# A change to a kernel

A Trainium2 kernel in Tile. Each change is traced through the code before it is run; then its result is given, and at the end why.

## The inputs

From the reference program:

~~~python
D_MODEL = 2048
BATCH = 1
SEQ = 256
DEPTH = 2
DEC_BATCH = 8
DEC_SEQ = 8
PAST_LEN = 2048
PAGE_SIZE = 128
GLA_HEADS = 4
GLA_KEY_DIM = D_MODEL // 2
GLA_VAL_DIM = D_MODEL
GLA_HEAD_K = GLA_KEY_DIM // GLA_HEADS
GLA_HEAD_V = GLA_VAL_DIM // GLA_HEADS
GLA_GATE_RANK = 16
GLA_GATE_TAU = 16.0
GLA_CHUNK = 64
GLA_IN_WIDTH = 2 * GLA_KEY_DIM + 2 * GLA_VAL_DIM + GLA_GATE_RANK
SG_WIDTH = D_MODEL
SG_GROUPS = 8
SG_GROUP_DIM = SG_WIDTH // SG_GROUPS
SG_CHUNK = 128
D_FF = 4 * D_MODEL
N_MIXERS = 2
N_GLA = (DEPTH + 1) // 2
N_SG = DEPTH // 2
DEEPNORM_ALPHA = (2.0 * DEPTH) ** 0.25
DEEPNORM_BETA = (8.0 * DEPTH) ** -0.25
LN_EPS = 1e-5
HEAD_NORM_EPS = 1e-6
kernel_name = "gla_gmlp_hybrid_deepnorm_step"
_drawn_inputs = setup_inputs
def setup_inputs(seed: int = 0) -> dict:
    key = jax.random.key(seed)
    ks = jax.random.split(key, 24)
    nrm = lambda k, shape, s: jax.random.normal(k, shape, jnp.float32) * s
    return {
        "x_prompt": nrm(ks[0], (BATCH, SEQ, D_MODEL), 1.0),
        "x_sample": nrm(ks[1], (DEC_BATCH, DEC_SEQ, D_MODEL), 1.0),
        "state_gla": nrm(ks[2], (N_GLA, DEC_BATCH, GLA_HEADS, GLA_HEAD_K, GLA_HEAD_V), 1.0),
        "gla_w_in": nrm(ks[3], (N_GLA, D_MODEL, GLA_IN_WIDTH), D_MODEL ** -0.5),
        "gla_w_gate": nrm(ks[4], (N_GLA, GLA_GATE_RANK, GLA_KEY_DIM), GLA_GATE_RANK ** -0.5),
        "gla_b_gate": nrm(ks[5], (N_GLA, GLA_KEY_DIM), 0.1),
        "gla_norm_g": 1.0 + nrm(ks[6], (N_GLA, GLA_HEADS, GLA_HEAD_V), 0.02),
        "gla_w_out": nrm(ks[7], (N_GLA, GLA_VAL_DIM, D_MODEL), GLA_VAL_DIM ** -0.5 * DEEPNORM_BETA),
        "sg_w_in": nrm(ks[8], (N_SG, D_MODEL, 2 * SG_WIDTH), D_MODEL ** -0.5),
        "sg_b_in": nrm(ks[9], (N_SG, 2 * SG_WIDTH), 0.02),
        "sg_v_norm_g": 1.0 + nrm(ks[10], (N_SG, SG_WIDTH), 0.02),
        "sg_v_norm_b": nrm(ks[11], (N_SG, SG_WIDTH), 0.02),
        "sg_w_spatial": nrm(ks[12], (N_SG, SG_GROUPS, SG_CHUNK, SG_CHUNK), SG_CHUNK ** -0.5),
        "sg_b_spatial": 1.0 + nrm(ks[13], (N_SG, SG_GROUPS, SG_CHUNK), 0.02),
        "sg_w_out": nrm(ks[14], (N_SG, SG_WIDTH, D_MODEL), SG_WIDTH ** -0.5 * DEEPNORM_BETA),
        "mlp_w1": nrm(ks[15], (DEPTH, D_MODEL, D_FF), D_MODEL ** -0.5),
        "mlp_w2": nrm(ks[16], (DEPTH, D_FF, D_MODEL), D_FF ** -0.5 * DEEPNORM_BETA),
        "ln1_g": 1.0 + nrm(ks[17], (DEPTH, D_MODEL), 0.02),
        "ln1_b": nrm(ks[18], (DEPTH, D_MODEL), 0.02),
        "ln2_g": 1.0 + nrm(ks[19], (DEPTH, D_MODEL), 0.02),
        "ln2_b": nrm(ks[20], (DEPTH, D_MODEL), 0.02),
    }
def setup_inputs(seed=0):
    import zlib
    import numpy as np
    out = dict(_drawn_inputs(seed))
    spreads = {}
    factors = {'gla_norm_g': 22.099, 'sg_v_norm_g': 8.079, 'sg_v_norm_b': 8.262, 'sg_b_spatial': 26.13}
    for name, (base, spread) in spreads.items():
        noise = np.random.default_rng([zlib.crc32(name.encode()), seed]).standard_normal(out[name].shape)
        drawn = base * np.exp(spread * noise) if base else spread * noise
        out[name] = __import__('jax').numpy.asarray(drawn.astype(out[name].dtype))
    for name, factor in factors.items():
        out[name] = (out[name] * factor).astype(out[name].dtype)
    return out
~~~

## The kernel

This version passes the check below.

~~~python
from contextlib import ExitStack
import concourse.bass as bass
import concourse.tile as tile
from concourse import mybir
from concourse._compat import with_exitstack
from concourse.masks import make_identity
F32 = mybir.dt.float32
F32R = mybir.dt.float32r
I32 = mybir.dt.int32
AF = mybir.ActivationFunctionType
ALU = mybir.AluOpType
AX = mybir.AxisListType
P = 128
D = 2048
KT = D // P
TP = 256
DB, DS = 8, 8
T = TP + DB * DS
TW = T + 2
H = 4
DK, DV = 256, 512
CH = 64
NCH = TP // CH
ALPHA = (2.0 * 2) ** 0.25
LN_EPS = 1e-5
HEAD_EPS = 1e-6
TAU = 16.0
UK = 4
UN = 256
NU = KT // UK
WARM = 9
LINE = 64
BIG = KT * T + LINE
V_BG, V_NG = 0, 8
V_L1G, V_L1B, V_L2G, V_L2B = 24, 56, 88, 120
V_SB, V_SG, V_SBB = 152, 184, 200
V_N = 216
class Ring:
    def __init__(self, pool, tag):
        self.pool, self.tag, self.gap = pool, tag, False
    def part(self, p, name):
        t = self.pool.tile([P, UK, UN], F32R, tag=p + self.tag, name=name)
        if not self.gap:
            self.pool.tile([P, LINE // 4], F32, tag="gap", name=name + "_gap", bufs=1)
            self.gap = True
        return t
class Side:
    def __init__(self, steps, units):
        self.steps, self.units = list(steps), units
    def __call__(self):
        n = -(-len(self.steps) // max(self.units, 1))
        self.units -= 1
        for _ in range(n):
            self.steps.pop(0)()
    def flush(self):
        while self.steps:
            self.steps.pop(0)()
@with_exitstack
def step_kernel(ctx: ExitStack, tc: tile.TileContext, A):
    nc = tc.nc
    uid = [0]
    def nm(s):
        uid[0] += 1
        return f"{s}_{uid[0]}"
    cp = ctx.enter_context(tc.tile_pool(name="cp", bufs=1))
    big = ctx.enter_context(tc.tile_pool(name="big", bufs=1))
    wraw = ctx.enter_context(tc.tile_pool(name="wraw", bufs=3))
    wa = ctx.enter_context(tc.tile_pool(name="wa", bufs=4))
    mm = ctx.enter_context(tc.tile_pool(name="mm", bufs=4, space=bass.MemoryType.PSUM))
    gls = ExitStack()
    gl = gls.enter_context(tc.tile_pool(name="gl", bufs=4, space=bass.MemoryType.PSUM))
    mx = None
    rings = [Ring(wa, "a")]
    turn = [0]
    banks = [0]
    units = [0]
    def mmtile(n=T):
        if mx is not None:
            banks[0] = (banks[0] + 1) % 6
        return (mx if banks[0] > 3 else mm).tile([P, n], F32, tag="mm", name=nm("mm"), padded_shape=[P, 512])
    def gltile(n=512):
        return gl.tile([P, n], F32, tag="gl", name=nm("gl"), padded_shape=[P, 512])
    vec = cp.tile([P, V_N], F32, tag="vec", name="vec")
    nc.gpsimd.dma_start(vec[:], A["vec"])
    ident = cp.tile([P, P], F32, tag="ident", name="ident")
    make_identity(nc, ident[:])
    ones = cp.tile([P, P], F32, tag="ones", name="ones")
    nc.vector.memset(ones[:], 1.0)
    ones_r = cp.tile([P, P], F32R, tag="ones_r", name="ones_r")
    nc.vector.memset(ones_r[:].bitcast(F32), 1.0)
    eps_l = cp.tile([P, 1], F32, tag="epsl", name="eps_l")
    nc.vector.memset(eps_l[:], LN_EPS)
    eps_h = cp.tile([P, 1], F32, tag="epsh", name="eps_h")
    nc.vector.memset(eps_h[:], HEAD_EPS)
    cp.tile([P, LINE - 8], F32, tag="fill", name="fill")
    def col(c):
        return vec[:, c : c + 1]
    def unit(w, row0, q, col0, ring):
        raw = wraw.tile([P, UK, UN], F32, tag="raw", name=nm("raw"))
        src = w[row0 // (UK * P) + q, col0 // UN]
        hi = ring.part("h", nm("wh"))
        lo = ring.part("l", nm("wl"))
        units[0] += 1
        step = 2 if units[0] <= 2 else UK
        for k in range(0, UK, step):
            nc.sync.dma_start(raw[:, k : k + step, :], src[:, k : k + step, :])
        step = 1 if units[0] == 1 else step
        for k in range(0, UK, step):
            ks = slice(k, k + step)
            if units[0] == 1:
                before_unit(k)
            nc.scalar.copy(hi[:, ks, :], raw[:, ks, :])
            nc.vector.tensor_sub(lo[:, ks, :], raw[:, ks, :], hi[:, ks, :].bitcast(F32))
        return hi, lo
    def warm_up():
        ps = gltile(P)
        for _ in range(WARM):
            nc.tensor.matmul(ps[:], ones[:], ones[:], start=True, stop=True)
    def next_ring():
        turn[0] += 1
        return rings[turn[0] % len(rings)]
    def mm3(ps, wh, wl, kk, n, rh, rl, k, c0, cn, first, last):
        s = slice(n * P, (n + 1) * P)
        x_h, x_l = rh[:, k, c0 : c0 + cn], rl[:, k, c0 : c0 + cn]
        nc.tensor.matmul(ps, wl[:, kk, s], x_h, start=first, stop=False)
        nc.tensor.matmul(ps, wh[:, kk, s], x_l, start=False, stop=False)
        nc.tensor.matmul(ps, wh[:, kk, s], x_h, start=False, stop=last)
    def group(w, row0, cols, rh, rl, evict, side=None, width=T, before=None):
        ps = [mmtile(width) for _ in range(2 * len(cols))]
        for q in range(NU):
            if before is not None:
                before(q)
            for i, c in enumerate(cols):
                wh, wl = unit(w, row0, q, c, next_ring())
                for n in range(2):
                    for kk in range(UK):
                        k = q * UK + kk
                        mm3(ps[2 * i + n][:], wh, wl, kk, n, rh, rl, k, 0, width, k == 0, k == KT - 1)
                if side is not None:
                    side()
        for n in range(2 * len(cols)):
            evict(n, ps[n])
    def rsqrt(out, src, scale, eps, eps_t, pool):
        w = pool.tile([P, T], F32, tag="nw", name=nm("nw"), bufs=1)
        y = pool.tile([P, T], F32, tag="ny", name=nm("ny"), bufs=1)
        nc.scalar.activation(y[:], src, AF.Abs_reciprocal_sqrt, bias=eps_t[:], scale=scale)
        nc.vector.tensor_scalar(w[:], src, -0.5 * scale, -0.5 * eps, op0=ALU.mult, op1=ALU.add)
        nc.vector.tensor_mul(w[:], w[:], y[:])
        nc.vector.tensor_mul(w[:], w[:], y[:])
        nc.vector.scalar_tensor_tensor(out, w[:], 1.5, y[:], op0=ALU.add, op1=ALU.mult)
    lp = l2 = z = None
    w_in = A["gla_w_in"]
    C_Q, C_K, C_V, C_R = 0, H * DK, 2 * H * DK, 2 * H * DK + H * DV
    def bigtile(tag, dt, name, width=T):
        t = (lp if tag == "b1" else big).tile([P, BIG], dt, tag=tag, name=nm(name))
        start = LINE // 2 if width == T else 0
        return t[:, start : start + KT * width].rearrange("p (k t) -> p k t", t=width)
    def parts(pair, name, width=T):
        return bigtile(pair + "0", F32R, name + "h", width), bigtile(pair + "1", F32R, name + "l", width)
    xh, xl = parts("a", "x")
    o_all = bigtile("b0", F32, "o_all")
    gst = ExitStack()
    gp = gst.enter_context(tc.tile_pool(name="gp", bufs=1))
    g2 = gst.enter_context(tc.tile_pool(name="g2", bufs=2))
    g3 = gst.enter_context(tc.tile_pool(name="g3", bufs=4))
    xT = A["xT"].rearrange("(k p) t -> p k t", p=P)
    def x_in(q):
        raws = []
        for k in range(4 * q, 4 * q + 4, 2):
            raw = g3.tile([P, 2, DV], F32, tag="st", name=nm("xr"))
            (nc.sync if q else nc.scalar).dma_start(raw[:, :, 0:T], xT[:, k : k + 2, :])
            raws.append(raw)
        return raws
    def x_parts(ks, xr):
        nc.scalar.copy(xh[:, ks, 0:T], xr)
        nc.vector.tensor_sub(xl[:, ks, 0:T], xr, xh[:, ks, 0:T].bitcast(F32))
    def load_x(q):
        for i, raw in enumerate(x_in(q)):
            x_parts(slice(4 * q + 2 * i, 4 * q + 2 * i + 2), raw[:, :, 0:T])
    first_x = x_in(0)
    def before_unit(k):
        x_parts(slice(k, k + 1), first_x[k // 2][:, k % 2 : k % 2 + 1, 0:T])
    smask = gp.tile([P, T], F32, tag="smask", name="smask")
    nc.vector.memset(smask[:], 1.0)
    nc.vector.memset(smask[:, 0:TP:CH], 0.0)
    nc.vector.memset(smask[:, TP:T:DS], 0.0)
    W0, W1 = TP, TP - P
    mf = gp.tile([P, DV], F32, tag="kip", name="mf")[:, 0 : W0 + W1]
    nc.gpsimd.memset(mf, 1.0)
    for c0, w in ((0, W0), (W0, W1)):
        nc.gpsimd.affine_select(out=mf[:, c0 : c0 + w], in_=mf[:, c0 : c0 + w], compare_op=ALU.is_ge, fill=0.0,
                                base=0, pattern=[[1, w]], channel_multiplier=-1)
    mask_p = gp.tile([P, W0 + W1], I32, tag="maskp", name="mask_p")
    nc.vector.tensor_copy(mask_p[:], mf)
    ms2 = []
    for c in range(2):
        m = gp.tile([P, 4, DS], F32, tag=f"ms{c}", name=f"ms{c}")
        nc.gpsimd.memset(m[:], 1.0)
        nc.gpsimd.affine_select(out=m[:], in_=m[:], compare_op=ALU.is_ge, fill=0.0, base=-DS * c,
                                pattern=[[-32, 4], [0, DS]], channel_multiplier=1)
        nc.gpsimd.affine_select(out=m[:], in_=m[:], compare_op=ALU.is_ge, fill=0.0, base=DS * c,
                                pattern=[[32, 4], [1, DS]], channel_multiplier=-1)
        ms2.append(m)
    nc.vector.tensor_add(ms2[0][:], ms2[0][:], ms2[1][:])
    mask_s = gp.tile([P, 4, DS], I32, tag="masks", name="mask_s")
    nc.vector.tensor_copy(mask_s[:], ms2[0][:])
    scp = gp.tile([P, W0 + W1], F32, tag="scp", name="scp")
    nc.gpsimd.memset(scp[:], 0.0)
    scs = gp.tile([P, 2, 32], F32, tag="scs", name="scs")
    nc.gpsimd.memset(scs[:], 0.0)
    scst = gp.tile([P, 2, P], F32R, tag="scst", name="scst")
    nc.gpsimd.memset(scst[:].bitcast(F32), 0.0)
    QW = P + DS
    qm = gp.tile([P, 2, DB * QW], F32R, tag="qm", name="qm")
    nc.gpsimd.memset(qm[:].bitcast(F32), 0.0)
    fac = gp.tile([P, 2, 9], F32, tag="fac", name="fac")
    nc.vector.memset(fac[:], 1.0)
    kz = gp.tile([P, 4, 2, 2, P], F32R, tag="kz", name="kz")
    nc.gpsimd.memset(kz[:].bitcast(F32), 0.0)
    glow = gp.tile([96, T], F32R, tag="glow", name="glow")
    wgr = gp.tile([P, 2, TP], F32, tag="sq", name="wgr")[:, 0, :].rearrange("p (k n) -> p k n", n=16)
    wg2 = gp.tile([96, H * DK], F32R, tag="wg2", name="wg2")
    def load_gates():
        nc.sync.dma_start(wgr, A["gla_w_low"])
        wgr2 = gp.tile([P, 4, DV], F32, tag="vtp", name="wgr2")[:].rearrange("p a b -> p (a b)")[:, 0 : H * DK]
        for i in range(6):
            nc.sync.dma_start(wgr2[16 * i : 16 * (i + 1), :], A["gla_w_gate"])
        nc.scalar.copy(wg2[:], wgr2[0:96])
        nc.vector.tensor_sub(wg2[64:96, :], wgr2[64:96], wg2[64:96, :].bitcast(F32))
    def low_gate():
        wgp = []
        for i in range(2):
            t = g3.tile([P, 2, DV], F32R, tag="st", name=nm("wgp"))
            v = t[:].rearrange("p a (b c) -> p (a b) c", c=P)
            nc.vector.memset(t[:].bitcast(F32), 0.0)
            ks = slice(8 * i, 8 * i + 8)
            v3 = v[:, :, 0:96].rearrange("p k (c h n) -> p k c h n", c=3, h=2)
            w3 = wgr[:, ks, :].unsqueeze(2).to_broadcast([P, 8, 3, 16])
            nc.scalar.copy(v3[:, :, :, 0, :], w3)
            nc.vector.tensor_sub(v3[:, :, :, 1, :], w3, v3[:, :, :, 0, :].bitcast(F32))
            wgp.append(v)
        ps = gltile(T)
        for k in range(KT):
            lhs = wgp[k // 8][:, k % 8, :]
            nc.tensor.matmul(ps[:], lhs, xl[:, k, 0:T], start=(k == 0), stop=False)
            nc.tensor.matmul(ps[:], lhs, xh[:, k, 0:T], start=False, stop=(k == KT - 1))
        nc.scalar.copy(glow[:], ps[0:96, :])
        nc.vector.tensor_sub(glow[32:64, :], ps[32:64, :], glow[32:64, :].bitcast(F32))
    S0 = A["state"]
    SO = A["o_state_s"]
    def bc4(ap):
        return ap.rearrange("p (b o t) -> p b o t", b=DB, o=1)
    def pairs(t):
        return t[:].rearrange("p (a v f) -> p a v f", a=2, v=2)
    def chunks(ap):
        return ap.rearrange("p (n w) -> p n w", w=CH)
    def gather(dst, blk, q, queue=nc.gpsimd):
        n = blk.shape[1] // P
        src = blk.rearrange("p (n q f) -> p n q f", q=4, f=32)
        out = dst.rearrange("p (n i f) -> p n i f", i=4, f=32)
        for i in range(4):
            queue.dma_start(out[32 * q : 32 * (q + 1), :, i, :], src[32 * i : 32 * (i + 1), :, q, :])
    class Head:
        def __init__(hd, h):
            hd.h = h
            hd.eb, hd.ei, hd.ee = {}, {}, {}
        def tiles(hd):
            hd.qd = gp.tile([P, 2, T], F32, tag="qd", name=nm("qd"))
            hd.qx = gp.tile([P, 2, 5 * CH], F32, tag="qx", name=nm("qx"))
            hd.kip = gp.tile([P, 2, TP], F32, tag="kip", name=nm("kip"))
            hd.kte = gp.tile([P, 2, T], F32, tag="kte", name=nm("kte"))
            hd.kis = gp.tile([P, 2, DB, 4, DS], F32, tag="kis", name=nm("kis"))
            hd.ktp = gp.tile([P, 2, 2, P], F32, tag="ktp", name=nm("ktp"))
            hd.va = gp.tile([P, 2, 2, 2, 2, P], F32, tag="vtp", name=nm("va"))
        def vt_prompt(hd, vt, blk):
            return hd.va[:, vt // 2, 0, vt % 2, blk, :]
        def v_prompt(hd, blk):
            return hd.va[:, :, 0, :, blk, :]
        def v_sample(hd, g):
            return hd.va[:, :, 1, :, g, :].bitcast(F32R)
        def gate_logits(hd):
            hd.dec = g2.tile([P, 2, NCH + DB], F32, tag="dec", name=nm("dec"))
            for kt in range(2):
                hd.eb[kt] = g2.tile([P, T], F32, tag="eb", name=nm("eb"))
                hd.ei[kt] = g2.tile([P, T], F32, tag="ei", name=nm("ei"))
                f = 2 * hd.h + kt
                ps = gltile(T)
                nc.tensor.matmul(ps[:], wg2[:, f * P : (f + 1) * P], glow[:], start=True, stop=True)
                nc.scalar.activation(hd.eb[kt][:], ps[:], AF.Abs, bias=col(V_BG + f))
                nc.vector.tensor_scalar(hd.ei[kt][:], ps[:], col(V_BG + f), 0.0, op0=ALU.add, op1=ALU.min)
            for kt in range(2):
                nc.scalar.activation(hd.eb[kt][:], hd.eb[kt][:], AF.Exp, scale=-1.0)
        def gate_sums(hd):
            for kt in range(2):
                b = g = hd.eb[kt]
                mn = hd.ei[kt]
                hd.ee[kt] = ee = g2.tile([P, T], F32, tag="ee", name=nm("ee"))
                nc.scalar.activation(g[:], g[:], AF.Ln, bias=1.0)
                nc.vector.tensor_sub(mn[:], mn[:], g[:])
                nc.vector.tensor_tensor_scan(b[:], smask[:], mn[:], 0.0, op0=ALU.mult, op1=ALU.add)
                for c0, n, w in ((0, NCH, CH), (TP, DB, DS)):
                    v = b[:, c0 : c0 + n * w].rearrange("p (n w) -> p n w", w=w)
                    nc.vector.tensor_sub(
                        ee[:, c0 : c0 + n * w].rearrange("p (n w) -> p n w", w=w),
                        v[:, :, w - 1 : w].to_broadcast([P, n, w]),
                        v,
                    )
        def gate_decays(hd):
            for kt in range(2):
                eb, ei, ee = hd.eb[kt], hd.ei[kt], hd.ee[kt]
                nc.scalar.activation(ei[:], eb[:], AF.Exp, scale=-1.0 / TAU)
                nc.scalar.activation(eb[:], eb[:], AF.Exp, scale=1.0 / TAU)
                nc.scalar.activation(ee[:], ee[:], AF.Exp, scale=1.0 / TAU)
                nc.vector.tensor_copy(hd.dec[:, kt, 0:NCH], eb[:, CH - 1 : TP : CH])
                nc.vector.tensor_copy(hd.dec[:, kt, NCH:], eb[:, TP + DS - 1 : T : DS])
            hd.factors()
        def factors(hd):
            d1, d2, d3 = (hd.dec[:, :, c : c + 1] for c in (1, 2, 3))
            nc.vector.tensor_copy(fac[:, :, 1:2], d1)
            nc.vector.tensor_mul(fac[:, :, 2:3], d1, d2)
            nc.vector.tensor_copy(fac[:, :, 4:5], d2)
            nc.vector.tensor_copy(fac[:, :, 7:8], d3)
            nc.vector.tensor_mul(fac[:, :, 6:7], d2, d3)
            nc.vector.tensor_mul(fac[:, :, 5:6], fac[:, :, 2:3], d3)
        def blocks(hd, pool, tag):
            return pool.tile([P, 4, TP], F32, tag=tag, name=nm("blk"))
        def ev_k(hd, kt, ps):
            ei, ee = hd.ei[kt], hd.ee[kt]
            kte = hd.kte[:, kt, :]
            nc.vector.tensor_mul(kte, ps[:], ee[:])
            nc.vector.tensor_mul(hd.kip[:, kt, :], ps[:, 0:TP], ei[:, 0:TP])
            nc.vector.tensor_mul(
                hd.kis[:, kt],
                bc4(ps[:, TP:T]).to_broadcast([P, DB, 4, DS]),
                bc4(ei[:, TP:T]).to_broadcast([P, DB, 4, DS]),
            )
            kend = g2.tile([P, TP], F32, tag="vfm", name=nm("kend"), bufs=1)
            nc.vector.tensor_mul(chunks(kend[:]), chunks(kte[:, 0:TP]),
                                 fac[:, kt, 5:9].unsqueeze(2).to_broadcast([P, NCH, CH]))
            kst = g2.tile([P, DB, 4, DS], F32, tag="vst", name=nm("kst"))
            two = [P, DB, 2, DS]
            hi = kst[:, :, 0:2, :]
            nc.scalar.copy(hi.bitcast(F32R), bc4(kte[:, TP:T]).to_broadcast(two))
            nc.vector.tensor_sub(kst[:, :, 2:4, :], bc4(kte[:, TP:T]).to_broadcast(two), hi)
            if kt == 0:
                hd.kb = hd.blocks(gp, "blk")
            nc.vector.transpose(hd.kb[:, kt, :], kend[:])
            nc.vector.transpose(hd.kb[:, 2 + kt, :], kst[:].rearrange("p b c t -> p (b c t)"))
            if kt == 1:
                for q in range(4):
                    hd.gather_kz(q)
        def gather_kz(hd, q):
            kb = hd.kb[:].rearrange("p a b -> p (a b)")
            gather(kz[:, q].bitcast(F32).rearrange("p k b f -> p (k b f)"), kb[:, 2 * TP :], q, nc.gpsimd)
        def gather_k(hd, q):
            kb = hd.kb[:].rearrange("p a b -> p (a b)")
            gather(hd.ktp[:].rearrange("p k b f -> p (k b f)"), kb[:, 0 : 2 * TP], q, nc.sync if hd.h == H - 1 else nc.gpsimd)
        def ev_q(hd, kt, ps):
            qd = hd.qd[:, kt, :]
            nc.vector.scalar_tensor_tensor(qd, ps[:], DK ** -0.5, hd.eb[kt][:], op0=ALU.mult, op1=ALU.mult)
            qx = chunks(hd.qx[:, kt, :])
            for c0, n in ((0, 3), (3, 2)):
                nc.vector.tensor_mul(qx[:, c0 : c0 + n, :], chunks(qd[:, (NCH - n) * CH : TP]),
                                     fac[:, kt, c0 : c0 + n].unsqueeze(2).to_broadcast([P, n, CH]))
            qs = qd[:, TP:T].rearrange("p (b t) -> p b t", t=DS)
            qv = qm[:, kt, :].rearrange("p (b w) -> p b w", w=QW)
            nc.scalar.copy(qv[:, :, 0:DS], qs)
            nc.vector.tensor_sub(qv[:, :, DB * DS : DB * DS + DS], qs, qv[:, :, 0:DS].bitcast(F32))
        def ev_v(hd, vt, ps):
            if vt % 2 == 0:
                hd.vb[vt // 2] = hd.blocks(*((g3, "st") if vt else (gp, "blk")))
            vb = hd.vb[vt // 2]
            nc.vector.transpose(vb[:, vt % 2, :], ps[:, 0:TP])
            vst = g2.tile([P, DB, 4, DS], F32, tag="vst", name=nm("vst"))
            two = [P, DB, 2, DS]
            hi = vst[:, :, 0::2, :]
            nc.scalar.copy(hi.bitcast(F32R), bc4(ps[:, TP:T]).to_broadcast(two))
            nc.vector.tensor_sub(vst[:, :, 1::2, :], bc4(ps[:, TP:T]).to_broadcast(two), hi)
            hd.vst.append(vst)
            if vt % 2:
                for v in range(2):
                    nc.vector.transpose(vb[:, 2 + v, :], hd.vst.pop(0)[:].rearrange("p b c t -> p (b c t)"))
        def gather_v(hd, i):
            for q in range(4):
                gather(hd.va[:, i].rearrange("p c v b f -> p (c v b f)"),
                          hd.vb[i][:].rearrange("p a b -> p (a b)"), q)
        def project_kq(hd, side):
            h = hd.h
            def ev(n, ps):
                if n == 0:
                    side.flush()
                (hd.ev_k if n < 2 else hd.ev_q)(n % 2, ps)
            group(w_in, 0, (C_K + h * DK, C_Q + h * DK), xh, xl, ev, side)
        def project_v(hd, side):
            c = C_V + hd.h * DV
            hd.vb, hd.vst = {}, []
            def ev(n, ps):
                if n == 2:
                    if hd.h:
                        side.flush()
                    hd.tiles()
                    hd.gather_v(0)
                hd.ev_v(n, ps)
                if n == 3:
                    hd.gather_v(1)
            if hd.h == 0:
                group(w_in, 0, (c, c + UN), xh, xl, ev, side)
            else:
                for v0 in (0, 2):
                    group(w_in, 0, (c + v0 * P,), xh, xl, lambda n, ps, v0=v0: ev(v0 + n, ps), side)
        def project_r(hd, side):
            hd.sr = []
            def ev(n, ps):
                sr = g2.tile([P, T], F32, tag="sr", name=nm("sr"), bufs=4)
                nc.scalar.activation(sr[:], ps[:], AF.Silu)
                hd.sr.append(sr)
            for v0 in (0, 2):
                group(w_in, 0, (C_R + hd.h * DV + v0 * P,), xh, xl, ev, side)
        def weigh(hd):
            for n in range(4):
                f = 4 * hd.h + n
                o = o_all[:, f, 0:T]
                nc.vector.scalar_tensor_tensor(o, o, col(V_NG + f), hd.sr[n][:], op0=ALU.mult, op1=ALU.mult)
        def finish(hd):
            for n in range(4):
                o = o_all[:, 4 * hd.h + n, 0:T]
                nc.vector.tensor_mul(o, o, hd.rs[:])
        def prompt_scores(hd):
            pc = gltile(W0 + W1)
            for kt in range(2):
                for c in range(NCH):
                    rows = slice((c % 2) * CH, (c % 2 + 1) * CH)
                    d0 = c * CH if c < 2 else W0 + (c - 2) * CH
                    nc.tensor.matmul(pc[rows, d0 : d0 + CH], hd.kip[:, kt, c * CH : (c + 1) * CH],
                                     hd.qd[:, kt, c * CH : (c + 1) * CH], start=(kt == 0 and c < 2),
                                     stop=(kt == 1 and c == NCH - 1))
                    if c < NCH - 1:
                        w = (NCH - 1 - c) * CH
                        rhs = hd.qd[:, kt, TP - CH : TP] if c == 2 else hd.qx[:, kt, 3 * CH * c : 3 * CH * c + w]
                        nc.tensor.matmul(pc[rows, d0 + CH : d0 + CH + w], hd.kte[:, kt, c * CH : (c + 1) * CH], rhs,
                                         start=False, stop=(kt == 1 and c == 2))
            for r0, a, b in ((0, 0, W0 + W1), (CH, CH, W0), (CH, W0 + CH, W0 + W1)):
                rows = slice(r0, r0 + CH)
                nc.vector.copy_predicated(scp[rows, a:b], mask_p[rows, a:b], pc[rows, a:b])
        def prompt_o(hd, i):
            h = hd.h
            if i == 0:
                hd.s1 = gp.tile([P, T], F32, tag="s1", name=nm("s1"))
            s1 = hd.s1
            po = gltile()
            pv = po[:].rearrange("p (v t) -> p v t", t=TP)
            for v in range(2):
                vt = 2 * i + v
                nc.tensor.matmul(pv[:, v, :], hd.vt_prompt(vt, 0), scp[:, 0:W0], start=(v == 0), stop=False)
                nc.tensor.matmul(pv[:, v, P:TP], hd.vt_prompt(vt, 1), scp[:, W0:], start=False, stop=(v == 1))
            nc.scalar.copy(o_all[:, 4 * h + 2 * i : 4 * h + 2 * i + 2, 0:TP], pv)
            sq = gp.tile([P, 2, TP], F32, tag="sq", name=nm("sq"))
            nc.scalar.activation(sq[:], pv, AF.Square)
            if i == 0:
                nc.vector.tensor_add(s1[:, 0:TP], sq[:, 0, :], sq[:, 1, :])
            else:
                for v in range(2):
                    nc.vector.tensor_add(s1[:, 0:TP], s1[:, 0:TP], sq[:, v, :])
        def prompt_state(hd, kt):
            if kt == 0:
                hd.S = g3.tile([P, 2, DV], F32, tag="st", name=nm("S"))
            pu = gltile()
            for blk in range(2):
                nc.tensor.matmul(pairs(pu), hd.ktp[:, kt, blk, :], hd.v_prompt(blk),
                                 start=(blk == 0), stop=(blk == 1))
            nc.scalar.copy(hd.S[:, kt, :], pu[:])
            if kt == 1:
                nc.gpsimd.dma_start(A["o_state_p"][hd.h].rearrange("(k p) v -> p k v", p=P), hd.S[:])
        def sample_scores(hd):
            hd.st = {}
            hd.load(0)
            hd.load(1)
            for g in range(2):
                pc = gltile(32)
                for kt in range(2):
                    ki = hd.kis[:, kt].rearrange("p b c t -> p (b c t)")
                    nc.tensor.matmul(pc[:], ki[:, g * P : (g + 1) * P],
                                     hd.qd[:, kt, TP + 32 * g : TP + 32 * (g + 1)], start=(kt == 0), stop=(kt == 1))
                nc.vector.copy_predicated(scs[:, g, :], mask_s[:].rearrange("p a b -> p (a b)"), pc[:])
                hi = scst[:, g, 32 * g : 32 * (g + 1)]
                nc.scalar.copy(hi, scs[:, g, :])
                nc.vector.tensor_sub(scst[:, g, 64 + 32 * g : 64 + 32 * (g + 1)], scs[:, g, :], hi.bitcast(F32))
        def load(hd, b):
            hd.st[b] = g3.tile([P, 2, DV], F32, tag="st", name=nm("st"))
            nc.sync.dma_start(hd.st[b][:], S0[b, hd.h].rearrange("(k p) v -> p k v", p=P))
        def sample_first(hd):
            hd.po = gltile()
            for g in range(2):
                nc.tensor.matmul(pairs(hd.po), scst[:, g, :], hd.v_sample(g), start=(g == 0), stop=False)
        def sample_step(hd, b, kt):
            g, i = b // 4, b % 4
            if kt == 0 and b + 2 < DB:
                hd.load(b + 2)
            st, po = hd.st[b], hd.po
            sth = g2.tile([P, DV], F32R, tag="sth", name=nm("sth"))
            stl = g2.tile([P, DV], F32R, tag="stl", name=nm("stl"))
            nc.scalar.copy(sth[:], st[:, kt, :])
            nc.vector.tensor_sub(stl[:], st[:, kt, :], sth[:].bitcast(F32))
            for part in (stl, sth):
                nc.tensor.matmul(po[:], qm[:, kt, b * P : (b + 1) * P], part[:], start=False,
                                 stop=(b == DB - 1 and kt == 1 and part is sth))
            pu = gltile()
            nc.tensor.matmul(pairs(pu), kz[:, i, kt, g, :], hd.v_sample(g), start=True, stop=True)
            nc.vector.scalar_tensor_tensor(st[:, kt, :], st[:, kt, :], hd.dec[:, kt, NCH + b : NCH + b + 1],
                                           pu[:], op0=ALU.mult, op1=ALU.add)
            if kt == 1:
                nc.gpsimd.dma_start(SO[b, hd.h].rearrange("(k p) v -> p k v", p=P), st[:])
        def sample_o(hd):
            h, s1 = hd.h, hd.s1
            os_ = gp.tile([P, DV], F32, tag="sq", name=nm("os"))
            nc.scalar.copy(os_[:], hd.po[:])
            pt = gltile()
            for vt in range(4):
                nc.tensor.transpose(pt[:, vt * P : (vt + 1) * P], os_[:, vt * P : (vt + 1) * P], ident[:])
            pv = pt[:].rearrange("p (v c t) -> p v c t", v=4, c=2)
            o_s = o_all[:, 4 * h : 4 * h + 4, TP:T]
            nc.scalar.copy(o_s, pv[:, :, 0, :])
            nc.vector.tensor_add(o_s, o_s, pv[:, :, 1, :])
            sq = g2.tile([P, 4, DB * DS], F32, tag="vfm", name=nm("sq"), bufs=1)
            nc.scalar.activation(sq[:], o_s, AF.Square)
            nc.vector.tensor_reduce(s1[:, TP:T], sq[:].rearrange("p v t -> p t v"), axis=AX.X, op=ALU.add)
            pr = gltile(T)
            nc.tensor.matmul(pr[:], ones[:], s1[:], start=True, stop=True)
            hd.rs = gp.tile([P, T], F32, tag="rs", name=nm("rs"))
            rsqrt(hd.rs[:], pr[:], 1.0 / DV, HEAD_EPS, eps_h, gp)
        def steps(hd):
            yield hd.sample_scores
            yield hd.prompt_scores
            yield hd.sample_first
            sample = [lambda b=b, kt=kt: hd.sample_step(b, kt) for b in range(DB) for kt in range(2)]
            prompt = {0: lambda: hd.prompt_o(0), 2: lambda: hd.prompt_o(1),
                      12: lambda: hd.prompt_state(0), 14: lambda: hd.prompt_state(1)}
            for i, x in enumerate(sample):
                if i in prompt:
                    yield prompt[i]
                yield (lambda x=x, q=i - 4: (hd.gather_k(q), x())) if 0 <= i - 4 < 4 else x
            yield hd.sample_o
            yield hd.weigh
            yield hd.finish
    hds = [Head(h) for h in range(H)]
    warm_up()
    for h, hd in enumerate(hds):
        gates = [hd.gate_logits, hd.gate_sums, hd.gate_decays]
        if h == 0:
            side = Side([lambda: None, lambda: load_x(1), lambda: None, lambda: load_x(2), lambda: load_gates(),
                         lambda: load_x(3), low_gate, *gates], 4 * NU)
            hd.project_v(side)
            hd.project_kq(side)
        else:
            hd.project_v(side)
            hd.project_kq(Side(gates, 2 * NU))
        side = Side(hd.steps(), 2 * NU + (2 * NU if h < H - 1 else 2))
        hd.project_r(side)
    oh, ol = parts("a", "o")
    def split_o(ks):
        for k in ks:
            nc.scalar.copy(oh[:, k, 0:T], o_all[:, k, 0:T])
            nc.vector.tensor_sub(ol[:, k, 0:T], o_all[:, k, 0:T], oh[:, k, 0:T].bitcast(F32))
    def second_half():
        nonlocal lp, l2, z, gl, mx
        side.flush()
        split_o(range(4 * (H - 1), 4 * H))
        gst.close()
        gls.close()
        gl = ctx.enter_context(tc.tile_pool(name="gs", bufs=2, space=bass.MemoryType.PSUM))
        mx = ctx.enter_context(tc.tile_pool(name="mx", bufs=2, space=bass.MemoryType.PSUM))
        banks[0] = 3
        lp = ctx.enter_context(tc.tile_pool(name="lp", bufs=1))
        l2 = ctx.enter_context(tc.tile_pool(name="l2", bufs=2))
        wb = ctx.enter_context(tc.tile_pool(name="wb", bufs=4))
        rings.append(Ring(wb, "b"))
        wb.tile([P, LINE // 4], F32, tag="fill", name="fill_b", bufs=1)
        z = lp.tile([P, KT, T], F32, tag="z", name="z")
        lp.tile([P, 3 * LINE // 4], F32, tag="fill", name="fill_l")
        for q in range(2):
            nc.gpsimd.dma_start(z[:, 8 * q : 8 * q + 8, :], xT[:, 8 * q : 8 * q + 8, :])
    class Norm:
        def __init__(self, src, vg, vb, raw=None, last=False):
            self.src, self.vg, self.vb, self.last = src, vg, vb, last
            self.A = lp.tile([P, T], F32, tag="stA", name=nm("stA"))
            self.Q = lp.tile([P, T], F32, tag="stQ", name=nm("stQ"))
            self.c = lp.tile([P, T], F32, tag="stc", name=nm("stc"))
            self.raw = None
            if raw is not None:
                self.raw = gh, gl_ = parts(raw, "dg", TW)
            if raw is not None and not last:
                for j, v in enumerate((vg, vb)):
                    one = slice(T + j, T + j + 1)
                    full = vec[:, v : v + KT].unsqueeze(2)
                    nc.scalar.copy(gh[:, :, one], full)
                    nc.vector.tensor_sub(gl_[:, :, one], full, gh[:, :, one].bitcast(F32))
        def square(self, j):
            s = l2.tile([P, T], F32, tag="s", name=nm("s"))
            nc.scalar.activation(s[:], self.src[:, j, 0:T], AF.Square)
            return s
        def total(self, x):
            hi = l2.tile([P, T], F32R, tag="r", name=nm("hi"))
            lo = l2.tile([P, T], F32R, tag="f", name=nm("lo"))
            nc.scalar.copy(hi[:], x)
            nc.vector.tensor_sub(lo[:], x, hi[:].bitcast(F32))
            p = gltile(T)
            nc.tensor.matmul(p[:], ones_r[:], lo[:], start=True, stop=False)
            nc.tensor.matmul(p[:], ones_r[:], hi[:], start=False, stop=not self.last)
            return p
        def take(self, j):
            A_, Q_, d = self.A[:], self.Q[:], self.src[:, j, 0:T]
            s = self.square(j) if j else None
            if j == 0:
                nc.scalar.copy(A_, d)
                nc.scalar.activation(Q_, d, AF.Square)
            elif j < KT - 2 or not self.last:
                nc.vector.tensor_add(A_, A_, d)
                nc.vector.tensor_add(Q_, Q_, s[:])
            if j == KT - (3 if self.last else 1):
                self.pA, self.pQ = self.total(A_), self.total(Q_)
            if j >= KT - 2 and self.last:
                nc.tensor.matmul(self.pA[:], ones[:], d, start=False, stop=(j == KT - 1))
                nc.tensor.matmul(self.pQ[:], ones[:], s[:], start=False, stop=(j == KT - 1))
            if self.raw is not None:
                gh, gl_ = self.raw[0][:, j, 0:T], self.raw[1][:, j, 0:T]
                g = 1.0 if self.last else col(self.vg + j)
                nc.scalar.activation(gh, d, AF.Identity, scale=g)
                nc.vector.scalar_tensor_tensor(gl_, d, g, gh.bitcast(F32), op0=ALU.mult, op1=ALU.subtract)
        def add(self, j):
            h_ = KT // 2
            if j == 0:
                return
            if j == 1:
                nc.vector.tensor_add(self.A[:], self.src[:, 0, 0:T], self.src[:, 1, 0:T])
            elif j < h_ - 1:
                nc.vector.tensor_add(self.A[:], self.A[:], self.src[:, j, 0:T])
            elif j >= h_:
                self.take(j)
            else:
                a = l2.tile([P, T], F32R, tag="r", name=nm("a"))
                nc.vector.tensor_add(a[:], self.A[:], self.src[:, j, 0:T])
                p = gltile(T)
                nc.tensor.matmul(p[:], ones_r[:], a[:], start=True, stop=True)
                nc.scalar.activation(self.c[:], p[:], AF.Copy, scale=1.0 / (h_ * P))
                for i in range(h_):
                    nc.vector.tensor_sub(self.src[:, i, 0:T], self.src[:, i, 0:T], self.c[:])
                    self.take(i)
        def close(self, between=lambda: None):
            m2 = l2.tile([P, T], F32, tag="m2", name=nm("m2"), bufs=1)
            self.nd = lp.tile([P, T], F32, tag="nd", name=nm("nd"))
            self.rstd = lp.tile([P, T], F32, tag="rstd", name=nm("rstd"))
            nc.scalar.activation(m2[:], self.pA[:], AF.Square, scale=1.0 / D)
            nc.scalar.activation(self.nd[:], self.pA[:], AF.Copy, scale=-1.0 / D)
            nc.vector.scalar_tensor_tensor(m2[:], self.pQ[:], 1.0 / D, m2[:], op0=ALU.mult, op1=ALU.subtract)
            between()
            rsqrt(self.rstd[:], m2[:], 1.0, LN_EPS, eps_l, l2)
        def apply(self, j, yh=None, yl=None):
            y = self.src[:, j, 0:T]
            t = l2.tile([P, T], F32, tag="t", name=nm("t"), bufs=3)
            nc.vector.tensor_add(t[:], self.nd[:], y)
            nc.vector.scalar_tensor_tensor(t[:], t[:], col(self.vg + j), self.rstd[:], op0=ALU.mult, op1=ALU.mult)
            if yh is not None:
                nc.scalar.activation(yh[:, j, 0:T], t[:], AF.Identity, bias=col(self.vb + j))
            nc.scalar.activation(y, t[:], AF.Identity, bias=col(self.vb + j))
            if yh is not None:
                nc.vector.tensor_sub(yl[:, j, 0:T], y, yh[:, j, 0:T].bitcast(F32))
        def correct(self, ps):
            wgb = l2.tile([P, 2], F32, tag="wgb", name=nm("wgb"), bufs=4)
            nc.scalar.copy(wgb[:], ps[:, T:TW])
            t = l2.tile([P, T], F32, tag="t", name=nm("t"), bufs=3)
            nc.vector.scalar_tensor_tensor(t[:], self.nd[:], wgb[:, 0:1], ps[:, 0:T], op0=ALU.mult, op1=ALU.add)
            nc.vector.tensor_mul(t[:], t[:], self.rstd[:])
            return t, wgb[:, 1:2]
    def gemm(w, row0, col0, rh, rl, evict, quad=False, side=None, before=None, before_last=None):
        i = 0
        while i < D // UN:
            n2 = 2 if quad and i == 0 else 1
            group(w, row0, [col0 + (i + m) * UN for m in range(n2)], rh, rl,
                  lambda n, ps, i=i: evict(2 * i + n, ps), side, before=before if i == 0 else before_last if i == D // UN - 1 else None)
            i += n2
    def gemm_of(norm, out, w, col0, evict_raw, evict):
        yh, yl = parts(out, "y")
        norm.close()
        side = Side([lambda j=j: norm.apply(j, yh, yl) for j in range(KT)], 3 * NU)
        group(w, 0, (col0, col0 + UN), *norm.raw, evict_raw, side, width=TW)
        side.flush()
        for i in range(2, D // UN):
            group(w, 0, (col0 + i * UN,), yh, yl, lambda n, ps, i=i: evict(2 * i + n, ps))
        return yh, yl
    def residual_gemm(w, rh, rl, row0, scale, vg, vb, raw, quad=False, side=None, before=None, last=False):
        norm = None
        def evict(j, ps):
            nonlocal norm
            if j == 0:
                norm = Norm(z, vg, vb, raw, last)
            zj = z[:, j, :]
            if j < KT // 2:
                nc.vector.scalar_tensor_tensor(zj, zj, scale, ps[:], op0=ALU.mult, op1=ALU.add)
            else:
                nc.vector.tensor_add(zj, zj, ps[:])
            norm.add(j)
            if j == KT // 2 - 1:
                for i in range(KT // 2, KT):
                    zi = z[:, i, :]
                    nc.vector.scalar_tensor_tensor(zi, zi, scale, norm.c[:], op0=ALU.mult, op1=ALU.subtract)
        gemm(w, row0, 0, rh, rl, evict, quad, side, before)
        return norm
    def mlp(i, norm, y_in, h_in, vg, vb, raw, last=False):
        w1, w2 = A["mlp_w1"][i], A["mlp_w2"][i]
        NC_ = 4
        for c in range(NC_):
            hs = []
            def sq_relu(j, x, r):
                if not hs:
                    hs.extend(parts(h_in, "h"))
                hh, hl = hs
                f = l2.tile([P, T], F32, tag="f", name=nm("f"))
                nc.vector.scalar_tensor_tensor(f[:], x, 0.0, r[:], op0=ALU.max, op1=ALU.mult)
                nc.scalar.copy(hh[:, j, 0:T], f[:])
                nc.vector.tensor_sub(hl[:, j, 0:T], f[:], hh[:, j, 0:T].bitcast(F32))
            def evict(j, ps):
                r = l2.tile([P, T], F32, tag="r", name=nm("r"))
                nc.scalar.activation(r[:], ps[:], AF.Relu)
                sq_relu(j, ps[:], r)
            def evict_raw(j, ps):
                t, wb_ = norm.correct(ps)
                r = l2.tile([P, T], F32, tag="r", name=nm("r"))
                nc.scalar.activation(r[:], t[:], AF.Relu, bias=wb_)
                sq_relu(j, r[:], r)
            if c == 0:
                yh, yl = gemm_of(norm, y_in, w1, 0, evict_raw, evict)
            else:
                gemm(w1, 0, c * D, yh, yl, evict)
            if c < NC_ - 1:
                def evz(j, ps, s=ALPHA if c == 0 else 1.0):
                    nc.vector.scalar_tensor_tensor(z[:, j, :], z[:, j, :], s, ps[:], op0=ALU.mult, op1=ALU.add)
                gemm(w2, c * D, 0, *hs, evz)
            else:
                return residual_gemm(w2, *hs, c * D, 1.0, vg, vb, raw, last=last)
    def before(q):
        if q == NU - 1:
            second_half()
        else:
            split_o(range(UK * q, UK * (q + 1)))
    norm = residual_gemm(A["gla_w_out"], oh, ol, 0, ALPHA, V_L1G, V_L1B, "b", quad=True,
                         side=side, before=before)
    norm = mlp(0, norm, "a", "b", V_L2G, V_L2B, "a")
    nv = v = wsT = bb = wss = u_st = vb = None
    def spatial():
        nonlocal wsT, bb, wss, u_st, vb
        bs = bigtile("a1", F32, "bsp", TW).rearrange("p k t -> p (k t)")
        wsT = bs[:, 0 : 8 * P].rearrange("p (g t) -> p g t", g=8)
        bb = bs[:, 8 * P : 16 * P].rearrange("p (g t) -> p g t", g=8)
        wss = bs[:, 16 * P : 20 * P].rearrange("p (g t) -> p g t", g=8)
        u_st = bs[:, 20 * P : 20 * P + 5 * T].rearrange("p (g t) -> p g t", g=5)
        vb = bs[:, 20 * P + 5 * T : 26 * P + 5 * T].rearrange("p (j t) -> p j t", j=2)
        nc.gpsimd.dma_start(wsT, A["sg_wT"])
        nc.gpsimd.affine_select(out=wsT, in_=wsT, compare_op=ALU.is_ge, fill=0.0, base=0,
                                pattern=[[0, 8], [1, P]], channel_multiplier=-1)
        nc.gpsimd.dma_start(bb, A["sg_bs"].partition_broadcast(P))
        nc.vector.memset(wss, 0.0)
        for b in range(DB):
            nc.gpsimd.dma_start(wss[DS * b : DS * (b + 1), :, DS * b : DS * (b + 1)],
                                A["sg_wT"][0:DS, :, 0:DS])
        nc.gpsimd.affine_select(out=wss, in_=wss, compare_op=ALU.is_ge, fill=0.0, base=0,
                                pattern=[[0, 8], [1, 64]], channel_multiplier=-1)
    def put_v(j, x, bias):
        nonlocal v, nv
        if j == 0:
            v = bigtile("a0", F32, "v")
            nv = Norm(v, V_SG, V_SBB)
        vj = v[:, j, 0:T]
        nc.scalar.activation(vj, x, AF.Gelu, bias=bias)
        if j >= KT // 2:
            nc.vector.tensor_sub(vj, vj, nv.c[:])
        nv.add(j)
        if j == 3:
            spatial()
    def ev_v_raw(j, ps):
        t, wb_ = norm.correct(ps)
        bias = l2.tile([P, 1], F32, tag="bias", name=nm("bias"))
        nc.vector.tensor_add(bias[:], wb_, col(V_SB + KT + j))
        put_v(j, t[:], bias[:])
    yh, yl = gemm_of(norm, "b", A["sg_w_in"], D, ev_v_raw, lambda j, ps: put_v(j, ps[:], col(V_SB + KT + j)))
    nv.close()
    oV = A["o_vT"].rearrange("(k p) t -> p k t", p=P)
    nc.vector.memset(vb[:, :, T:], 0.0)
    vts = {}
    MOVED = (2, 6, 10, 14)
    def mix2(j0):
        for j in range(j0, j0 + 2):
            nv.apply(j)
            if j0 in MOVED:
                nc.vector.transpose(vb[:, j - j0, 0:T], v[:, j, 0:T])
        nc.gpsimd.dma_start(oV[:, j0 : j0 + 2, :], v[:, j0 : j0 + 2, TP:T])
        vts[j0] = l2.tile([P, 6, P], F32, tag="vt", name=nm("vt"))
        if j0 in MOVED:
            for q in range(4):
                gather(vts[j0][:].rearrange("p n f -> p (n f)"), vb.rearrange("p j t -> p (j t)"), q)
    def by_pe(j):
        pt = gltile(3 * P)
        nc.vector.memset(pt[64:P, 2 * P :], 0.0)
        for i in range(3):
            c = slice(i * P, min((i + 1) * P, T))
            nc.tensor.transpose(pt[0 : c.stop - c.start, i * P : (i + 1) * P], v[:, j, c], ident[:])
        nc.scalar.copy(vts[j - j % 2][:, 3 * (j % 2) : 3 * (j % 2) + 3, :], pt[:].rearrange("p (b f) -> p b f", f=P))
    def mix(j):
        g = j // 2
        if j - j % 2 not in MOVED:
            by_pe(j)
        vt = vts[j // 2 * 2][:, 3 * (j % 2) : 3 * (j % 2) + 3, :]
        pm = gltile(T)
        for blk in range(2):
            nc.tensor.matmul(pm[:, blk * P : (blk + 1) * P], vt[:, blk, :], wsT[:, g, :], start=True, stop=True)
        nc.tensor.matmul(pm[:, TP:T], vt[:, 2, :], wss[:, g, :], start=True, stop=True)
        return pm, g
    def mixed(j, pm, g):
        for blk in range(2):
            nc.vector.tensor_add(v[:, j, blk * P : (blk + 1) * P], pm[:, blk * P : (blk + 1) * P], bb[:, g, :])
        nc.vector.tensor_add(
            v[:, j, TP:T].rearrange("p (b t) -> p b t", t=DS),
            pm[:, TP:T].rearrange("p (b t) -> p b t", t=DS),
            bb[:, g : g + 1, 0:DS].to_broadcast([P, DB, DS]),
        )
    def ev_u(j, ps):
        u = u_st[:, j % 5, :]
        nc.scalar.activation(u, ps[:], AF.Gelu, bias=col(V_SB + j))
        nc.vector.tensor_mul(v[:, j, 0:T], v[:, j, 0:T], u)
    steps = []
    for step in "n0 n2 m0 m1 n4 n6 m2 m3 m4 m5 n8 n10 m6 m7 m8 m9 n12 n14 m10 m11 m12 m13 m14 m15".split():
        j = int(step[1:])
        steps.append((lambda j=j: mix2(j)) if step[0] == "n" else lambda j=j: mixed(j, *mix(j)))
    side = Side(steps, 6 * NU)
    ph, pl = yh, yl
    def split_p(ks):
        for k in ks:
            nc.scalar.copy(ph[:, k, 0:T], v[:, k, 0:T])
            nc.vector.tensor_sub(pl[:, k, 0:T], v[:, k, 0:T], ph[:, k, 0:T].bitcast(F32))
    def before_last(q):
        if q:
            split_p(range(UK * (q - 1), UK * q))
    gemm(A["sg_w_in"], 0, 0, yh, yl, ev_u, side=side, before_last=before_last)
    split_p(range(UK * (NU - 1), KT))
    norm = residual_gemm(A["sg_w_out"], ph, pl, 0, ALPHA, V_L1G + KT, V_L1B + KT, "a", quad=True)
    norm = mlp(1, norm, "b", "a", V_L2G + KT, V_L2B + KT, "b", last=True)
    on_pool = (5, 9)
    dh, dl = norm.raw
    ps = {}
    t_pool = l2.tile([P, T], F32, tag="s", name="t_pool")
    ident_r = l2.tile([P, P], F32R, tag="s", name="ident_r")
    nc.gpsimd.tensor_copy(ident_r[:], ident[:])
    def put_d(j):
        ps[j] = mmtile()
        nc.tensor.matmul(ps[j][:], ident_r[:], dl[:, j, 0:T], start=True, stop=False)
        nc.tensor.matmul(ps[j][:], ident_r[:], dh[:, j, 0:T], start=False, stop=False)
    on_pe = [j for j in range(KT) if j not in on_pool]
    nh = l2.tile([P, T], F32R, tag="r", name="nh")
    nl = l2.tile([P, T], F32R, tag="f", name="nl")
    def split_mean():
        nc.scalar.copy(nh[:], norm.nd[:])
        nc.vector.tensor_sub(nl[:], norm.nd[:], nh[:].bitcast(F32))
    norm.close(split_mean)
    for j in on_pe[:6]:
        put_d(j)
    oT = A["o_yT"].rearrange("(k p) t -> p k t", p=P)
    m_pool = l2.tile([P, T], F32, tag="vt", name="m_pool")
    nc.gpsimd.tensor_mul(m_pool[:], norm.nd[:], norm.rstd[:])
    for j in range(KT):
        y, g, b = z[:, j, :], col(norm.vg + j), col(norm.vb + j)
        if j in on_pool:
            nc.gpsimd.tensor_mul(t_pool[:], y, norm.rstd[:])
            nc.gpsimd.tensor_add(t_pool[:], t_pool[:], m_pool[:])
            nc.gpsimd.tensor_scalar(y, t_pool[:], g, b, op0=ALU.mult, op1=ALU.add)
        else:
            if j not in ps:
                put_d(j)
            t = l2.tile([P, T], F32, tag="t", name=nm("t"), bufs=3)
            nc.tensor.matmul(ps[j][:], ident_r[:], nl[:], start=False, stop=False)
            nc.tensor.matmul(ps[j][:], ident_r[:], nh[:], start=False, stop=True)
            nc.vector.scalar_tensor_tensor(t[:], ps[j][:], g, norm.rstd[:], op0=ALU.mult, op1=ALU.mult)
            nc.scalar.activation(y, t[:], AF.Identity, bias=b)
        if j < 2:
            nc.sync.dma_start(oT[:, j, :], z[:, j, :])
        elif j % 2 == 1:
            nc.sync.dma_start(oT[:, j - 1 : j + 1, :], z[:, j - 1 : j + 1, :])
def kernel(**inputs):
    import numpy as np
    import concourse.bacc as _bacc
    import concourse.tile as _tile
    from concourse.bass_utils import run_bass_kernel_spmd as _run
    I = {k: np.asarray(v) for k, v in inputs.items()}
    def cols(*vs):
        return np.concatenate([v.reshape(-1, P) for v in vs], axis=0)
    vec = cols(I["gla_b_gate"][0], I["gla_norm_g"][0], I["ln1_g"], I["ln1_b"], I["ln2_g"], I["ln2_b"],
               I["sg_b_in"][0], I["sg_v_norm_g"][0], I["sg_v_norm_b"][0])
    x = np.concatenate([I["x_prompt"].reshape(TP, D), I["x_sample"].reshape(DB * DS, D)], axis=0)
    def by_units(w):
        *n, r, c = w.shape
        w = w.reshape(*n, r // (UK * P), UK, P, c // UN, UN)
        i = len(n)
        return w.transpose(*range(i), i, i + 3, i + 2, i + 1, i + 4)
    w_in, n_in = I["gla_w_in"][0], I["gla_w_in"].shape[2] - I["gla_w_gate"].shape[1]
    arrays = {
        "vec": vec.T,
        "xT": x.T,
        "state": I["state_gla"][0],
        "gla_w_in": by_units(w_in[:, :n_in]),
        "gla_w_low": w_in[:, n_in:].reshape(KT, P, -1).transpose(1, 0, 2),
        "gla_w_gate": I["gla_w_gate"][0],
        "gla_w_out": by_units(I["gla_w_out"][0]),
        "sg_w_in": by_units(I["sg_w_in"][0]),
        "sg_wT": I["sg_w_spatial"][0].transpose(2, 0, 1),
        "sg_bs": I["sg_b_spatial"][0],
        "sg_w_out": by_units(I["sg_w_out"][0]),
        "mlp_w1": by_units(I["mlp_w1"]),
        "mlp_w2": by_units(I["mlp_w2"]),
    }
    arrays = {k: np.ascontiguousarray(a) for k, a in arrays.items()}
    outs = {
        "o_yT": (D, T),
        "o_state_p": (H, DK, DV),
        "o_state_s": (DB, H, DK, DV),
        "o_vT": (D, DB * DS),
    }
    nc = _bacc.Bacc("TRN2", target_bir_lowering=False, num_devices=1)
    A = {k: nc.dram_tensor(k, a.shape, F32, kind="ExternalInput").ap() for k, a in arrays.items()}
    A.update({k: nc.dram_tensor(k, s, F32, kind="ExternalOutput").ap() for k, s in outs.items()})
    with _tile.TileContext(nc, schedule_with_timeline_sim=True) as tc:
        step_kernel(tc, A)
    r = _run(nc, [arrays], core_ids=[0]).results[0]
    y = np.asarray(r["o_yT"]).T
    return (
        np.ascontiguousarray(y[:TP]).reshape(1, TP, D),
        np.ascontiguousarray(y[TP:]).reshape(DB, DS, D),
        np.asarray(r["o_state_p"]).reshape(1, 1, H, DK, DV),
        np.asarray(r["o_state_s"]).reshape(1, DB, H, DK, DV),
        np.ascontiguousarray(np.asarray(r["o_vT"]).T).reshape(1, DB, DS, D),
    )
~~~

## The check

Each version is built for the chip and then run in the instruction-level simulator with its race detector on. The run must end, and the outputs must be finite and agree with the reference within bounds. A version can fail by a data race, a semaphore race, a deadlock, NaN or inf, wrong values, a read of memory that it has not written, or a refusal by the build. The simulator fills memory that was never written with NaN and refuses most reads of bytes that still belong to an earlier tile. Tile gives a tile its slot at its first write; tiles of one tag take their slots in the order in which the code first writes them, while other ready work may be reordered; a deadlock over slots is found when the kernel is built.

## Change 1, to the kernel above

~~~diff
--- before.py
+++ after.py
@@ -786,7 +786,7 @@
     oV = A["o_vT"].rearrange("(k p) t -> p k t", p=P)
     nc.vector.memset(vb[:, :, T:], 0.0)
     vts = {}
-    MOVED = (2, 6, 10, 14)
+    MOVED = (2, 6, 8, 12, 14)
     def mix2(j0):
         for j in range(j0, j0 + 2):
             nv.apply(j)
@@ -827,7 +827,7 @@
         nc.scalar.activation(u, ps[:], AF.Gelu, bias=col(V_SB + j))
         nc.vector.tensor_mul(v[:, j, 0:T], v[:, j, 0:T], u)
     steps = []
-    for step in "n0 n2 m0 m1 n4 n6 m2 m3 m4 m5 n8 n10 m6 m7 m8 m9 n12 n14 m10 m11 m12 m13 m14 m15".split():
+    for step in "n0 n2 m0 m1 n4 n6 m2 m3 m4 m5 n8 n10 m6 m7 n12 m10 m11 m8 m9 n14 m12 m13 m14 m15".split():
         j = int(step[1:])
         steps.append((lambda j=j: mix2(j)) if step[0] == "n" else lambda j=j: mixed(j, *mix(j)))
     side = Side(steps, 6 * NU)
~~~

### Trace

1. The diff.
- Hunk 1: `MOVED` drops 10 and gains 8 and 12. Pairs 8 and 12 now go through the DVE transpose into `vb` and the `gather`; pair 10 goes through `by_pe`. It touches `vb`, tag "vt" in `l2` (bufs=2) and PSUM pool "gs" (bufs=2).
- Hunk 2: the tail of the step list becomes `n12 m10 m11 m8 m9 n14 m12 m13 m14 m15`. The count stays 24, equal to `6 * NU`, so `Side` pops one step per unit.

2. Is each pair normed before it is mixed? `mix(j)` reads `vts[j // 2 * 2]`, set in `mix2`. m8/m9 follow n8, m10/m11 follow n10, m12/m13 follow n12, m14/m15 follow n14. All eight n steps and sixteen m steps appear once.

3. Does each `mixed(j)` come before `ev_u(j)`? Group i has 4 units and evicts j = 2i, 2i+1 after step 4(i+1). New positions, counted from 1: n0 1, n2 2, m0 3, m1 4, n4 5, n6 6, m2 7, m3 8, m4 9, m5 10, n8 11, n10 12, m6 13, m7 14, n12 15, m10 16, m11 17, m8 18, m9 19, n14 20, m12 21, m13 22, m14 23, m15 24.
- Group 0: m0, m1 by 4, met. Group 3: m6, m7 by 16, met at 14.
- Group 4: m8, m9 by 20, met at 19. Group 5: m10, m11 by 24, met at 17.
- Groups 6 and 7 evict after 24, when the list is empty.
The order of the arithmetic holds.

4. First writes of the "vt" tiles. `vts[j0] = l2.tile([P, 6, P], F32, tag="vt", ...)` has two slots, given at first write. A moved pair is first written by `gather(vts[j0]...)` in its n step. Any other pair is first written by `nc.scalar.copy(vts[j - j % 2]...)` in `by_pe`, at its first m step. The last reader is the PE matmul in the odd m step.
- vt0: written at 3, last read at 4.
- vt2: written at 2, last read at 8.
- vt4: written at 9, last read at 10.
- vt6: written at 6, last read at 14.
- vt8: written at 11, last read at 19.
- vt12: written at 15, last read at 22.
- vt10: written at 16, last read at 17.
- vt14: written at 20, last read at 24.

5. Slots by hand. vt2 and vt0 take both; vt0 frees at 4 and vt6 takes it at 6. vt2 frees at 8, vt4 holds that slot 9–10, vt8 takes it at 11. vt6 frees at 14 and vt12 takes it at 15. At 16 vt10 needs a slot while vt8 and vt12 are held: three live tiles on two slots. The passing order never exceeds two: vt10 was written at 12, vt8 at 15 after vt6 freed at 14, vt14 at 18 after vt8 freed at 16, vt12 at 21 after vt10 freed at 20.

6. Can reordering rescue it? The tag's write order is fixed as vt8, vt12, vt10, so vt10 waits for a release. Other ready work may move, so m8/m9 could in principle run ahead of m10 and free vt8. Their matmuls write `pm = gltile(T)`, tag "gl" in "gs", and that tag is also first written in code order:
- pt10 (`by_pe(10)`, `nc.vector.memset(pt[64:P, 2 * P :], 0.0)`), pm10, pt11, pm11, then pm8, pm9, then pm12, pm13.
- pm10 is first written by `nc.tensor.matmul(pm[...], vt[:, blk, :], wsT[:, g, :], ...)`, which reads vt10.
- vt10's first write needs vt8 or vt12 released.
- vt8 is released after the matmuls into pm9; vt12 after those into pm13. Both come after pm10 in the "gl" order.
So pm10 waits on vt10, vt10 on pm9 or pm13, and these on pm10. The cycle holds on every schedule.

7. Remaining places. `vb` is rewritten at n8, n12 and n14 after earlier gathers read it; Tile tracks that write-after-read on the `bs` tile. Its pad columns come from `nc.vector.memset(vb[:, :, T:], 0.0)`, traced before any step. `gather` with 768 columns gives n = 6 and fills all four quadrants of `vts[j0]`. `by_pe(10)` and `by_pe(11)` write slices 0:3 and 3:6, with rows 64–127 of the third block zeroed by the memset. Shapes and space are unchanged.

8. Weighing. Data order and coverage close in steps 2, 3 and 7. The one fault is the slot cycle of steps 5 and 6, certain on every schedule. A deadlock over slots is found when the kernel is built, so it should come before any simulation. The forecast is a deadlock.

Verdict before the run: it deadlocks (chance of passing: 4 in 100).

### Result

The version deadlocked.

~~~text
DeadlockException: Deadlock detected!
Tile dgh_2378_17524 (needed by I-17526, InstTensorCopy from kernel.py::595) is waiting for a slot of tag 'a0' of pool 'big' (bufs=1); all of that tag's slots are held by v_2059_14991.
Tile vt_2258_16472 (needed by I-16646, InstTensorCopy from kernel.py::806) is waiting for a slot of tag 'vt' of pool 'l2' (bufs=2); all of that tag's slots are held by vt_2252_16416, vt_2274_16594.
Tile wh_2386_17570 (needed by I-17573, InstTensorCopy from kernel.py::112) is waiting for a slot of tag 'ha' of pool 'wa' (bufs=4); all of that tag's slots are held by wh_2355_17312, wh_2361_17372, wh_2367_17432, wh_2373_17492.
Tile mm_2350_17280 (needed by I-17329, InstMatmult from kernel.py::125) is waiting for a slot of tag 'mm' of pool 'mx' (bufs=2); all of that tag's slots are held by mm_2320_16994, mm_2349_17279.
Tile mm_2380_17537 (needed by I-17545, InstMatmult from kernel.py::125) is waiting for a slot of tag 'mm' of pool 'mm' (bufs=4); all of that tag's slots are held by mm_2333_17119, mm_2334_17120, mm_2347_17277, mm_2348_17278.
Tile raw_2399_17695 (needed by I-17698, InstDMACopy from kernel.py::106) is waiting for a slot of tag 'raw' of pool 'wraw' (bufs=3); all of that tag's slots are held by raw_2385_17569, raw_2391_17629, raw_2396_17665.
Tile wh_2397_17666 (needed by I-17669, InstTensorCopy from kernel.py::112) is waiting for a slot of tag 'hb' of pool 'wb' (bufs=4); all of that tag's slots are held by wh_2364_17402, wh_2370_17462, wh_2383_17540, wh_2389_17600.
If the tiles on a line above must be live at the same time, raise bufs= for their tag or give some of them another tag.
  line 928, in kernel: with _tile.TileContext(nc, schedule_with_timeline_sim=True) as tc:
~~~

## Trying a fix

Steps 5 and 6 found this fault: vt_2258_16472, needed at kernel.py::806, waits for tag 'vt' (bufs=2), held by vt_2252_16416 and vt_2274_16594, likely pairs 10, 8 and 12. The repair must let pair 10 finish before n12's gather takes a slot.

~~~diff
--- before.py
+++ after.py
@@ -828,5 +828,5 @@
         nc.vector.tensor_mul(v[:, j, 0:T], v[:, j, 0:T], u)
     steps = []
-    for step in "n0 n2 m0 m1 n4 n6 m2 m3 m4 m5 n8 n10 m6 m7 n12 m10 m11 m8 m9 n14 m12 m13 m14 m15".split():
+    for step in "n0 n2 m0 m1 n4 n6 m2 m3 m4 m5 n8 n10 m6 m7 m10 m11 n12 m8 m9 n14 m12 m13 m14 m15".split():
         j = int(step[1:])
         steps.append((lambda j=j: mix2(j)) if step[0] == "n" else lambda j=j: mixed(j, *mix(j)))
~~~

The tag's write order becomes vt8, vt10, vt12, vt14. After m7 only vt8 is held; vt10 lives at steps 15 and 16, vt12 starts at 17, vt8 ends at 19 and vt14 starts at 20, so never more than two are live. The list keeps 24 steps, m8 and m9 still end at 19, before the limit of 20, and m11 ends at 16. The remaining risk is a fault in the moved pairs' gathers that the deadlock hid; their pattern is that of pairs 2 and 6. Chance of passing: 93 in 100.

The patched version passed the check.

The run confirms that with `n12` behind `m11` the build finds a slot order and the outputs agree; the patched version was not run on a chip. The patch cures the fault and keeps the new `MOVED`. It moves pair 12's gather from step 15 to step 17. The try said that pair 10 must finish before that gather; that is stricter than the fault asks. With `m8 m9` ahead of `m10 m11` after `n12`, vt8 is released before vt10 is written, so by the same count at most two tiles are live. Raising `bufs` for "vt" is another place, at 3072 bytes per partition, not tried for space.

## Why change 1 failed

The rule comes from the check: a tile gets its slot at its first write, and tiles of one tag are first written in code order. A reader that would free a slot cannot run ahead if its own PSUM tile is ordered behind that of the waiting tile's reader. Before the change, the order of steps together with `MOVED`, which decides whether a pair is first written in its n step or in its first m step, kept at most two "vt" tiles live.

On a chip. The build stops while the instructions are being ordered, so no program exists and nothing reaches a chip.

The trace in hindsight. The forecast was right. Steps 5 and 6 decided it, and both hold. The message confirms the wait on 'vt' by a copy and that the build found it. It lists no 'gl' wait, so step 6's closing edge rests on the stated ordering rule rather than on the message. The patched version passed with the same `MOVED` and the same 24 steps, so the new set of moved pairs can work with two slots. The fault was that set together with the order of the steps. By the count of step 5, change 1's order with the old `MOVED` keeps at most two tiles live (vt10 from 12 to 17, vt8 at 18 and 19), while the old order with the new `MOVED` needs a third at `m10`, with vt12 and vt14 held; neither was run.

To carry over. When a change reorders steps or moves a tile's first write to another step, list for each tag the steps of first write and last read, and count live tiles against `bufs`. Where the count exceeds it, check whether the releasing readers depend on the waiting tile, for instance because they write tiles of a tag whose order places them behind the waiting tile's own readers.
